# A change to a kernel

A Trainium2 kernel in raw Bass. Each change is traced through the code before it is run; then its result is given, and at the end why.

## The inputs

From the reference program:

~~~python
D_MODEL = 2048
BATCH = 1
SEQ = 256
DEPTH = 2
N_MIXERS = 4
DEEPNORM_ALPHA = (2.0 * DEPTH) ** 0.25
DEEPNORM_BETA = (8.0 * DEPTH) ** -0.25
LN_EPS = 1e-5
D_FF = 4 * D_MODEL
NEG_INF = -1e30
LRU_WIDTH = D_MODEL
LRU_BLOCKS = 8
LRU_BLOCK_W = LRU_WIDTH // LRU_BLOCKS
CONV_WIDTH = 4
LRU_C = 8.0
ATTN_HEAD_DIM = 128
ATTN_HEADS = D_MODEL // ATTN_HEAD_DIM
MOBA_BLOCK = 256
MOBA_TOPK = 3
MOBA_Q_CHUNK = 16
ROPE_THETA = 500000.0
ROPE_DIM = ATTN_HEAD_DIM // 4
RWKV_HEAD_DIM = 64
RWKV_HEADS = D_MODEL // RWKV_HEAD_DIM
RWKV_DECAY_LORA = 96
RWKV_AAA_LORA = 96
RWKV_GATE_LORA = 256
RWKV_LNX_EPS = 64e-5
POOL_WINDOWS = (2, 4, 8, 16)
POOL_GROUPS = len(POOL_WINDOWS)
POOL_GROUP_W = D_MODEL // POOL_GROUPS
kernel_name = "hybrid_rglru_moba_rwkv7_pool_deepnorm"
~~~

The reference program's inputs, by name, type and shape:

~~~text
x: float32 [1, 256, 2048]
ln_g: float32 [2, 2, 2048]
ln_b: float32 [2, 2, 2048]
mlp_w1: float32 [2, 2048, 8192]
mlp_w2: float32 [2, 8192, 2048]
rg_w_in: float32 [1, 2048, 4096]
rg_conv_w: float32 [1, 4, 2048]
rg_conv_b: float32 [1, 2048]
rg_gate_a_w: float32 [1, 8, 256, 256]
rg_gate_a_b: float32 [1, 8, 256]
rg_gate_x_w: float32 [1, 8, 256, 256]
rg_gate_x_b: float32 [1, 8, 256]
rg_lambda: float32 [1, 2048]
rg_w_out: float32 [1, 2048, 2048]
moba_w_qkv: float32 [1, 2048, 6144]
moba_w_out: float32 [1, 2048, 2048]
rwkv_mu: float32 [0, 6, 2048]
rwkv_w_rkv: float32 [0, 3, 2048, 2048]
rwkv_w0: float32 [0, 2048]
rwkv_w_w1: float32 [0, 2048, 96]
rwkv_w_w2: float32 [0, 96, 2048]
rwkv_a0: float32 [0, 2048]
rwkv_a_w1: float32 [0, 2048, 96]
rwkv_a_w2: float32 [0, 96, 2048]
rwkv_g_w1: float32 [0, 2048, 256]
rwkv_g_w2: float32 [0, 256, 2048]
rwkv_k_k: float32 [0, 2048]
rwkv_k_a: float32 [0, 2048]
rwkv_r_k: float32 [0, 32, 64]
rwkv_lnx_g: float32 [0, 2048]
rwkv_lnx_b: float32 [0, 2048]
rwkv_w_out: float32 [0, 2048, 2048]
pool_w: float32 [0, 4, 512, 512]
pool_scale: float32 [0, 2048]
~~~

## The kernel

This version passes the check below. Parts that the changes do not touch are left out, as marked.

~~~python
from contextlib import ExitStack
import numpy as np
import concourse.bass as bass
from concourse import mybir
F32 = mybir.dt.float32
F32R = mybir.dt.float32r
ALU = mybir.AluOpType
ACT = mybir.ActivationFunctionType
AX_X = mybir.AxisListType.X
P = 128
T = 256
D = 2048
NC = D // P
HALVES = T // P
GROUP = 4
NG = NC // GROUP
COLS = GROUP * P
KCH = 2
BLOCKS = NC // KCH
BLK = KCH * COLS
STAGE = 4
SPLITS = 8
AHEAD = 7
D_FF = 8192
SLABS = D_FF // D
# ... lines 26 to 33 left out
QK_SCALE = 128 ** -0.5
# ... lines 35 to 37 left out
B_G = B_GATES + BLOCKS
B_RO = B_G + NG * BLOCKS
B_MLP0 = B_RO + NG * BLOCKS
B_QKV = B_MLP0 + 2 * SLABS * NG * BLOCKS
B_MO = B_QKV + 3 * NG * BLOCKS
B_MLP1 = B_MO + NG * BLOCKS
B_END = B_MLP1 + 2 * SLABS * NG * BLOCKS
SLAB_BLOCKS = 2 * NG * BLOCKS
T_U, T_G, T_RO, T_MLP0, T_MO, T_MLP1 = 0, 4, 8, 12, 44, 48
R_X, R_CONV, R_RO, R_LN0, R_SQ0, R_LN1, R_ATT, R_LN2, R_SQ1 = 0, 8, 16, 24, 32, 64, 72, 80, 88
LATE = AHEAD + BLOCKS - 1
START = AHEAD + 2
NEXT = LATE + 3
STEPS = 2 * NG
# ... lines 52 to 57 stand in the diff
def build_trunk(nc, x, ln_g, ln_b, mlp_w1, mlp_w2, rg_w_in, rg_conv_w, rg_conv_b, rg_gate_a_w,
                rg_gate_a_b, rg_gate_x_w, rg_gate_x_b, rg_lambda, rg_w_out, moba_w_qkv, moba_w_out,
                rope, out):
    with ExitStack() as ctx:
        def sb(name, shape, dt=F32):
            return ctx.enter_context(nc.sbuf_tensor(name, shape, dt))
        def sem(name):
            return ctx.enter_context(nc.semaphore(name))
        xin = sb("xin", [P, NC, 2, T], F32R)
        hid = sb("hid", [P, NC, 2, T], F32R)
        gate = sb("gate", [P, NC * T])
        f1 = sb("f1", [P, NC * T])
        f2 = sb("f2", [P, NC * T])
        f3 = sb("f3", [P, NC * T])
        wst = sb("wst", [P, STAGE, BLK])
        wh = sb("wh", [P, SPLITS, BLK], F32R)
        wl = sb("wl", [P, SPLITS, BLK], F32R)
        prm = sb("prm", [P, 256])
        ident = sb("ident", [P, P])
# ... lines 77 to 83 left out
        tok = sb("tok", [P, 3, HALVES])
        stat = sb("stat", [P, 4, 8])
        ps = ctx.enter_context(nc.psum_tensor("ps", [P, 8, 512], F32))
        u3 = f1[:, :].rearrange("p (c t) -> p c t", t=T)
        r3 = f2[:, :].rearrange("p (c t) -> p c t", t=T)
        i3 = f3[:, :].rearrange("p (c t) -> p c t", t=T)
        acc = gate[:, :].rearrange("p (c t) -> p c t", t=T)
        qg = f3[:, 0:1024].rearrange("p (c t) -> p c t", t=T)
        kg = f3[:, 1024:2048].rearrange("p (c t) -> p c t", t=T)
        vg = f3[:, 2048:3072].rearrange("p (a n) -> p a n", a=HALVES)
        rot = f3[:, 3072:4096].rearrange("p (c t) -> p c t", t=T)
        sqr = f2[:, 0:1024].rearrange("p (q n) -> p q n", q=GROUP)
        quad = f2[:, 1024:2048].rearrange("p (i n) -> p i n", i=GROUP)
# ... lines 97 to 102 stand in the diff
        diag = f2[:, 0:4 * P].rearrange("p (h k n) -> p h k n", h=HALVES, k=2)
        norm_t = f3[:, :].rearrange("p (c t) -> p c t", t=T)
        std, rstd, shift = tok[:, 0, :], tok[:, 1, :], tok[:, 2, :]
        stage_full = [sem(f"stage_full{s}") for s in range(STAGE)]
        first_half = sem("first_half")
        first_hi = sem("first_hi")
# ... lines 109 to 112 left out
        wl_done = sem("wl_done")
        mm_done = sem("mm_done")
        pair_ready = sem("pair_ready")
        psum_free = sem("psum_free")
# ... lines 117 to 126 left out
        hl_copied = sem("hl_copied")
# ... lines 128 to 142 left out
        prepped = sem("prepped")
# ... lines 144 to 158 left out
        h0_ready = sem("h0_ready")
        qk_link = sem("qk_link")
        qk_ready = sem("qk_ready")
        scores_done = sem("scores_done")
        att_link = sem("att_link")
        bias_ready = sem("bias_ready")
# ... lines 165 to 172 stand in the diff
        out_link = sem("out_link")
        q_ready = sem("q_ready")
        out_shift = sem("out_shift")
        diag_ready = sem("diag_ready")
        out_sum = sem("out_sum")
        out_act = sem("out_act")
        out_done = sem("out_done")
# ... lines 180 to 185 stand in the diff
            return ps[:, 4 + k % 4, :].rearrange("p (c t) -> p c t", t=T)
        def cols_of(w, first):
            return w.rearrange("(b k p) n -> b p k n", k=KCH, p=P)[:, :, :, bass.ds(first, COLS)]
        block = ctx.enter_context(nc.Block())
        @block.sync
        def _(sp):
            def load_block(src, kb, b):
                slot = kb % STAGE
                if b is not None:
                    sp.wait_ge(wl_done, b - (STAGE - 1))
                sp.dma_start(wst[:, slot, :].rearrange("p (k n) -> p k n", k=KCH), src)\
                  .then_inc(stage_full[slot], 16)
            def load_turn(w, col, b, also={}):
                col = sp.snap(col)
                src = cols_of(w, col)
                for kb in range(BLOCKS):
                    if kb in also:
                        also[kb]()
                    load_block(src[kb], kb, b + kb)
# ... lines 205 to 207 left out
            for kb in range(BLOCKS):
                pair = slice(kb * KCH * P, (kb + 1) * KCH * P)
                sp.dma_start(res[:, :, pair], x_src[:, :, pair]).then_inc(x_loaded[kb], 16)
# ... lines 211 to 234 left out
            for g in range(NG):
                cols = slice(g * COLS, (g + 1) * COLS)
# ... lines 237 to 247 left out
            def load_mlp(layer, b0, sq0, free):
                w2 = mlp_w2[layer].rearrange("(s r) n -> s r n", r=D)
                def squares_out(s, t):
                    sp.wait_ge(psum_free, free + s * (2 * NG) + t + 1)
                    for i in range(GROUP):
                        sp.dma_start(to_quad[i], sqr[i * 32:(i + 1) * 32, :, :]).then_inc(sq_out, 16)
                def squares_back(s, t):
                    sp.wait_ge(sq_out, (sq0 + s * NG + t + 1) * (16 * GROUP))
                    sp.dma_start(quad, by_quad.rearrange("p (i n) -> p i n", i=GROUP)).then_inc(sq_back, 16)
                def load_w2(s, t, b):
                    slab = sp.snap(s + 0)
                    col = sp.snap(t * COLS)
                    for kb in range(BLOCKS):
                        src = w2[bass.ds(slab, 1), kb * KCH * P:(kb + 1) * KCH * P, bass.ds(col, COLS)]
                        load_block(src.rearrange("s (k p) n -> p (s k) n", p=P), kb, b + kb)
                def load_w2_pair(s, b, also):
                    slab = sp.snap(s + 0)
                    for n, (t, kb) in enumerate(W2_ORDER):
                        if n in also:
                            also[n]()
                        src = w2[bass.ds(slab, 1), kb * KCH * P:(kb + 1) * KCH * P, t * COLS:(t + 1) * COLS]
                        load_block(src.rearrange("s (k p) n -> p (s k) n", p=P), n, b + n)
                with sp.Fori(0, SLABS) as s:
                    def squares(t):
                        return {2: lambda: squares_out(s, t), 3: lambda: squares_back(s, t)}
                    with sp.Fori(0, 2) as t:
                        load_turn(mlp_w1[layer], s * D + t * COLS, b0 + s * SLAB_BLOCKS + t * BLOCKS)
                    for t in range(2, NG):
                        load_turn(mlp_w1[layer], s * D + t * COLS, b0 + s * SLAB_BLOCKS + t * BLOCKS, squares(t - 2))
                    bw = b0 + NG * BLOCKS + s * SLAB_BLOCKS
                    load_w2_pair(s, bw, {**squares(2), **{BLOCKS + n: f for n, f in squares(3).items()}})
                    with sp.Fori(2, NG) as t:
# ... lines 280 to 291 stand in the diff
                for g in range(1, NG):
                    sp.wait_ge(out_done, h * (NG - 1) + g)
                    cols = slice(g * COLS, (g + 1) * COLS)
                    sp.dma_start(out[0, h * P:(h + 1) * P, cols], res[:, h, cols]).then_inc(stored, 16)
            sp.wait_ge(stored, 16 * HALVES * NG)
        @block.gpsimd
        def _(pool):
            pool.memset(ident[:, :], 0.0).then_inc(consts, 1)
            pool.memset(ones[:, :], 1.0 / D).then_inc(consts, 1)
# ... lines 301 to 308 left out
            for n in range(3):
                for g in (2, 3):
                    cols = slice(g * COLS, (g + 1) * COLS)
                    pool.wait_ge(ln_inv, 2 * n + 1)
                    pool.tensor_scalar(res[:, 0, cols], res[:, 0, cols], mv[:, 0, 0:1], rstd[:, 0:1],
                                       ALU.subtract, ALU.mult).then_inc(z_pool, 1)
        @block.tensor
        def _(pe):
            one_by_one = [(n, low) for n in range(GROUP) for low in range(2)]
            by_twos = [(n, low) for m in range(0, GROUP, 2) for low in range(2) for n in (m, m + 1)]
            def turn(src, half, b, ready, between={}, halved=False):
                dst = banks(half)
                for kb in range(BLOCKS):
                    if kb in between:
                        between[kb]()
                    pe.wait_ge(pair_ready, ready + (kb + 1))
                    if halved and kb == 0:
                        pe.wait_ge(first_lo, 1)
                    else:
                        pe.wait_ge(wl_done, b + kb + 1)
                    for c in range(kb * KCH, (kb + 1) * KCH):
                        if halved and c == 1:
                            pe.wait_ge(wl_done, 1)
                        s = c // KCH % SPLITS
                        for n, low in (by_twos if kb == 0 else one_by_one):
                            w = slice(c % KCH * COLS + n * P, c % KCH * COLS + (n + 1) * P)
                            if low:
                                mm = pe.matmul(dst[:, n, 0:T], wl[:, s, w], src[:, c, 0, :],
                                               start=False, stop=(c == NC - 1))
                            else:
                                pe.matmul(dst[:, n, :], wh[:, s, w], src[:, c, :, :], start=(c == 0), stop=False)
                    mm.then_inc(mm_done, 1)
            def token_step(src, half, a, c, part, low, at=None):
                s = (c // KCH if at is None else at) % SPLITS
                w = slice(c % KCH * COLS, (c % KCH + 1) * COLS)
                return pe.matmul(banks(half)[:, a, :], src[:, c, part, a * P:(a + 1) * P],
                                 (wl if low else wh)[:, s, w], start=(c == 0 and part + low == 0),
                                 stop=(c == NC - 1 and low == 1))
            def token_turn(src, half, b, ready):
                for kb in range(BLOCKS):
                    pe.wait_ge(pair_ready, ready + (kb + 1))
                    pe.wait_ge(wl_done, b + kb + 1)
                    for c in range(kb * KCH, (kb + 1) * KCH):
                        for part, low in ((0, 0), (1, 0), (0, 1)):
                            for a in range(HALVES):
                                mm = token_step(src, half, a, c, part, low)
# ... lines 355 to 434 left out
            def token_pair(src, b, ready, free):
                for j in range(2):
                    pe.wait_ge(psum_free, free + (j - 1))
                    token_turn(src, j, b + j * BLOCKS, ready)
# ... lines 439 to 474 left out
            def begun_turn(n, b, ready):
                for kb in range(BLOCKS):
                    if kb >= BEGUN:
                        pe.wait_ge(h0_ready, NG * n + kb // 2 + 1)
                    pe.wait_ge(pair_ready, ready + (kb + 1))
                    pe.wait_ge(wl_done, b + kb + 1)
                    for c in range(kb * KCH, (kb + 1) * KCH):
                        s = c // KCH % SPLITS
                        for m, low in (by_twos if kb == BEGUN else one_by_one):
                            w = slice(c % KCH * COLS + m * P, c % KCH * COLS + (m + 1) * P)
                            if low:
                                mm = pe.matmul(ps[:, m, 0:T], wl[:, s, w], xin[:, c, 0, :],
                                               start=False, stop=(c == NC - 1))
                            elif kb < BEGUN:
                                pe.matmul(half_of(ps[:, m, :], 1), wh[:, s, w], xin[:, c, :, P:T],
                                          start=False, stop=False)
                            else:
                                pe.matmul(ps[:, m, :], wh[:, s, w], xin[:, c, :, :], start=False, stop=False)
                    mm.then_inc(mm_done, 1)
            def begun_token_turn(n, b, ready):
                for kb in range(BLOCKS):
                    if kb >= BEGUN:
                        pe.wait_ge(h0_ready, NG * n + kb // 2 + 1)
                    pe.wait_ge(pair_ready, ready + (kb + 1))
                    pe.wait_ge(wl_done, b + kb + 1)
                    for c in range(kb * KCH, (kb + 1) * KCH):
                        for part, low in ((0, 0), (1, 0), (0, 1)):
                            for a in range(HALVES):
                                if a or low or kb >= BEGUN:
                                    mm = token_step(xin, 0, a, c, part, low)
                    mm.then_inc(mm_done, 1)
            def output_sums(free):
                pe.wait_ge(psum_free, free + 1)
# ... lines 508 to 511 left out
                for h in range(HALVES):
                    pe.wait_ge(diag_ready, 2 * h + 2)
                    pe.matmul(ps[:, h, :], diag[:, h, 0, :], res[:, h, 0:COLS], start=False, stop=False)
                    pe.matmul(ps[:, h, :], diag[:, h, 1, :], gain_row[:, 0:COLS], start=False, stop=True)\
                      .then_inc(out_sum, 1)
            def last_pair(b, ready, free, n):
                pe.wait_ge(psum_free, free - 1)
                token_turn(hid, 0, b, ready)
                pe.wait_ge(psum_free, free)
                last_token_turn(b + BLOCKS, ready, n)
                if n == 3:
# ... lines 523 to 530 stand in the diff
                pe.wait_ge(psum_free, free)
# ... lines 532 to 548 stand in the diff
                               ready_h + s * (2 * NG), free + NG + s * (2 * NG) + 2)
                def w1(s):
                    with pe.Fori(0, NG // 2) as h:
                        token_pair(xin, b0 + s * SLAB_BLOCKS + h * (2 * BLOCKS), ready_x, free + s * (2 * NG) + h * 2)
                w2(0)
                with pe.Fori(1, SLABS - 1) as s:
                    w1(s)
                    w2(s)
                s = SLABS - 1
                w1(s)
                out = b0 + NG * BLOCKS + s * SLAB_BLOCKS
                free_out = free + NG + s * 2 * NG
                w2_pair(s)
# ... lines 562 to 614 stand in the diff
        def _(act):
            def split_hi(b, turn_no, off):
                slot = off % STAGE
                act.wait_ge(stage_full[slot], turn_no * (16 * BLOCKS // STAGE) + 16 * (off // STAGE + 1))
                if not (isinstance(b, int) and b + off < SPLITS):
                    act.wait_ge(mm_done, b + (off - (SPLITS - 1)))
                act.activation(wh[:, off % SPLITS, :], wst[:, slot, :], ACT.Copy).then_inc(wh_done, 1)
            def splits(b, turn_no, lo=AHEAD, hi=AHEAD + BLOCKS):
                for off in range(lo, hi):
                    split_hi(b, turn_no, off)
            def take_hl(half, b, dst, done):
                act.wait_ge(mm_done, b + BLOCKS)
                act.activation(dst, banks(half)[:, :, T:2 * T], ACT.Copy).then_inc(done, 1)
            first = cols_of(rg_w_in[0], D)
            for q, landed in enumerate((first_half, stage_full[0])):
                act.dma_start(wst[:, 0, q * COLS:(q + 1) * COLS], first[0, :, q, :]).then_inc(landed, 16)
            act.dma_start(wst[:, 1, :].rearrange("p (k n) -> p k n", k=KCH), first[1]).then_inc(stage_full[1], 16)
            act.wait_ge(consts, 3)
            act.activation(eps[:, :], ones[:, 0:1], ACT.Copy, scale=LN_EPS * D).then_inc(eps_ready, 1)
            for k in range(BLOCKS):
                act.wait_ge(xt_done, k + 1)
                act.activation(xin[:, k * KCH:(k + 1) * KCH, 0, :], xt_bank(k), ACT.Copy).then_inc(xt_hi, 1)
                if k == 0:
                    for q, (landed, done) in enumerate(((first_half, first_hi), (stage_full[0], wh_done))):
                        act.wait_ge(landed, 16)
                        act.activation(wh[:, 0, q * COLS:(q + 1) * COLS], wst[:, 0, q * COLS:(q + 1) * COLS],
                                       ACT.Copy).then_inc(done, 1)
                else:
                    split_hi(0, 0, k)
            def conv_hi_part(g):
                act.wait_ge(conv_link, (g + 1) * (CONV - 1))
                rows = slice(g * GROUP, (g + 1) * GROUP)
                act.activation(hid[:, rows, 0, :], acc[:, rows, :], ACT.Copy).then_inc(conv_hi, 1)
            def conv_start(g):
                act.wait_ge(psum_free, T_U + g + 1)
                for c in range(g * GROUP, (g + 1) * GROUP):
                    tap = C_CONVW + (CONV - 1) * NC + c
                    ins = act.activation(acc[:, c, :], u3[:, c, :], ACT.Identity,
                                         scale=prm[:, tap:tap + 1], bias=prm[:, C_CONVB + c:C_CONVB + c + 1])
# ... lines 654 to 668 left out
            for gt in range(4):
                splits(B_GATES, B_GATES // BLOCKS, AHEAD + 2 * gt, AHEAD + 2 * gt + 1)
                act.wait_ge(mm_done, B_GATES + 2 * gt + 2)
                dst, bias = ((r3, C_BA), (i3, C_BX))[gt % 2]
# ... lines 673 to 704 left out
            for t in range(NG):
                b, no = B_G + t * BLOCKS, B_G // BLOCKS + t
# ... lines 707 to 718 left out
            def norm_value(n, h, g):
                bank = 6 + g % 2 if h == 0 else 4 + g
                act.wait_ge(xt_done, STEPS * (n + 1) + h * NG + g + 1)
                for q in range(GROUP):
                    c = g * GROUP + q
                    gain, bias = C_LNG + n * NC + c, C_LNB + n * NC + c
                    ins = act.activation(norm_t[:, c, h * P:(h + 1) * P], ps[:, bank, q * P:(q + 1) * P], ACT.Identity,
                                         scale=prm[:, gain:gain + 1], bias=prm[:, bias:bias + 1])
# ... lines 727 to 732 left out
            def last_pair(b, no, n):
                splits(b, no, START, NEXT - 1)
                b, no = b + BLOCKS, no + 1
                if n == 2:
                    act.wait_ge(prepped, NG * (n + 1))
                    for dst, src in ((gain_row, ln_g), (bias_row, ln_b)):
                        act.dma_start(dst, src[1, 0:1, :].to_broadcast([P, D])).then_inc(rows_loaded, 16)
                act.wait_ge(ln_var, 2 * n + 1)
                act.activation(std[:, 0:1], mv[:, 0, 1:2], ACT.Sqrt, bias=eps[:, 0:1]).then_inc(ln_root, 1)
# ... lines 742 to 749 left out
                act.activation(std[:, 1:2], mv[:, 1, 1:2], ACT.Sqrt, bias=eps[:, 0:1]).then_inc(ln_root, 1)
                if n == 3:
                    output_half(1)
                    for h in range(HALVES):
                        act.wait_ge(out_sum, h + 1)
                        act.activation(res[:, h, 0:COLS], ps[:, h, :], ACT.Copy).then_inc(out_act, 1)
                        act.wait_ge(out_act, h + 1)
                        act.dma_start(out[0, h * P:(h + 1) * P, 0:COLS], res[:, h, 0:COLS]).then_inc(stored, 16)
                    return
                norm_value(n, 0, 3)
                for g in range(NG):
                    norm_value(n, 1, g)
                    if g >= 1:
# ... lines 763 to 770 stand in the diff
                    act.wait_ge(sq_turned, sq + s * NG + t + 1)
                    act.activation(hid[:, t * GROUP:(t + 1) * GROUP, 0, :], sq_t, ACT.Copy).then_inc(sq_hi, 1)
                def w1_turns(s):
                    for t in range(NG):
                        b, no = b0 + s * SLAB_BLOCKS + t * BLOCKS, b0 // BLOCKS + s * (2 * NG) + t
                        splits(b, no, START, START + 1)
# ... lines 777 to 779 left out
                        act.wait_ge(mm_done, b + BLOCKS)
                        if t:
                            act.wait_ge(sq_turned, sq + s * NG + t)
                        for a in range(HALVES):
                            by_part = sqr.rearrange("p q (c a r) -> p a c q r", c=GROUP, a=HALVES)[:, a]
                            by_col = banks(t % 2)[:, a, :].rearrange("p (c q r) -> p c q r", c=GROUP, q=GROUP)
                            act.activation(by_part, by_col, ACT.Relu).then_inc(sq_relu, 1)
                        splits(b, no, LATE, NEXT)
                def w2_turns(s, last):
                    for t in range(last):
                        b, no = b0 + NG * BLOCKS + s * SLAB_BLOCKS + t * BLOCKS, b0 // BLOCKS + NG + s * (2 * NG) + t
# ... lines 791 to 798 left out
                if n == 3:
                    act.wait_ge(prepped, NG * (n + 1))
                    for dst, src in ((gain_row, ln_g), (bias_row, ln_b)):
                        act.dma_start(dst, src[1, 1:2, :].to_broadcast([P, D])).then_inc(rows_loaded, 16)
                w1_turns(s)
                w2_turns(s, 2)
                out = b0 + NG * BLOCKS + s * SLAB_BLOCKS + 2 * BLOCKS
# ... lines 806 to 840 stand in the diff
        def _(dve):
            def split_lo(b, off):
                dve.wait_ge(wh_done, b + (off + 1))
                if not (isinstance(b, int) and b + off < SPLITS):
                    dve.wait_ge(mm_done, b + (off - (SPLITS - 1)))
                dve.tensor_tensor(wl[:, off % SPLITS, :], wst[:, off % STAGE, :], wh[:, off % SPLITS, :],
                                  ALU.subtract).then_inc(wl_done, 1)
            def splits(b, lo=AHEAD, hi=AHEAD + BLOCKS):
                for off in range(lo, hi):
                    split_lo(b, off)
# ... lines 851 to 853 left out
            for k in range(BLOCKS):
                rows = slice(k * KCH, (k + 1) * KCH)
                dve.wait_ge(xt_hi, k + 1)
                dve.tensor_tensor(xin[:, rows, 1, :], xt_bank(k), xin[:, rows, 0, :], ALU.subtract)\
                   .then_inc(pair_ready, 1)
# ... lines 859 to 866 left out
            links = [0]
# ... lines 868 to 982 left out
            def cols_for(g):
                return slice(g * COLS, (g + 1) * COLS)
            def prepare(n, g):
                if n < 0:
                    dve.wait_ge(x_again[g], 16)
                    dve.tensor_scalar(res[:, :, cols_for(g)], res[:, :, cols_for(g)], ALPHA, None, ALU.mult)\
                       .then_inc(prepped, 1)
                else:
                    dve.wait_ge(rows_loaded, 32 * (n + 1))
                    dve.wait_ge(xt_done, STEPS * (n + 2))
                    dve.scalar_tensor_tensor(
                        out=res[:, :, cols_for(g)], in0=res[:, :, cols_for(g)], scalar=ALPHA,
                        in1=gain_row[:, cols_for(g)].unsqueeze(1).to_broadcast([P, HALVES, COLS]),
                        op0=ALU.mult, op1=ALU.mult).then_inc(res_link, 1)
                    dve.wait_ge(res_link, NG * n + g + 1)
                    dve.scalar_tensor_tensor(
                        out=res[:, :, cols_for(g)],
                        in0=bias_row[:, cols_for(g)].unsqueeze(1).to_broadcast([P, HALVES, COLS]), scalar=ALPHA,
                        in1=res[:, :, cols_for(g)], op0=ALU.mult, op1=ALU.add).then_inc(prepped, 1)
            def add_turn(half, b, cols):
                dve.wait_ge(mm_done, b + BLOCKS)
                dve.tensor_tensor(res[:, :, cols], res[:, :, cols], banks(half)[:, 0:HALVES, :], ALU.add)\
                   .then_inc(psum_free, 1)
            def statistics(g, free):
                dve.wait_ge(psum_free, free)
                for h in range(HALVES):
                    dve.bn_stats(bnst[:, h, g, :], res[:, h, cols_for(g)]).then_inc(ln_stat, 1)
            def last_turn(b, free, n):
# ... lines 1011 to 1034 left out
                def split_norm(h, g):
                    rows, cols = slice(g * GROUP, (g + 1) * GROUP), slice(h * P, (h + 1) * P)
# ... lines 1037 to 1040 left out
                    low = dve.tensor_tensor(xin[:, rows, 1, cols], norm_t[:, rows, cols], xin[:, rows, 0, cols],
# ... lines 1042 to 1046 left out
                def finish(h):
# ... lines 1048 to 1056 left out
                    for g in range(1, NG):
                        dve.wait_ge(out_link, (NG - 1) * h + g)
                        dve.scalar_tensor_tensor(out=res[:, h, cols_for(g)], in0=res[:, h, cols_for(g)],
                                                 scalar=rstd[:, h:h + 1], in1=bias_row[:, cols_for(g)],
                                                 op0=ALU.mult, op1=ALU.add).then_inc(out_done, 1)
# ... lines 1062 to 1080 left out
                    z(1, g0)
                split_norm(1, 0)
                split_norm(1, 1)
                splits(b, BLOCKS + 4, BLOCKS + 5)
                split_norm(1, 2)
                splits(b, BLOCKS + 5, BLOCKS + 6)
# ... lines 1087 to 1095 stand in the diff
                        last_turn(b, free + t, n)
                        return
                    splits(b, START, LATE)
                    dve.wait_ge(prepped, NG * n + t + 1)
                    add_turn(t % 2, b, cols_for(t))
                    splits(b, LATE, NEXT if t < NG - 2 else NEXT - 1)
                    statistics(t, free + t + 1)
            def mlp(b0, sq, free, n):
# ... lines 1104 to 1107 left out
                def squares_lo(s, t):
                    rows = slice(t * GROUP, (t + 1) * GROUP)
                    dve.wait_ge(sq_hi, sq + s * NG + t + 1)
                    dve.tensor_tensor(hid[:, rows, 1, :], sq_t, hid[:, rows, 0, :], ALU.subtract)\
                       .then_inc(pair_ready, 2)
# ... lines 1113 to 1127 left out
                def w2_turn(s, t, b):
                    held = (W2_DONE[0] - BLOCKS, W2_DONE[1] - 2 * BLOCKS)
# ... lines 1130 to 1155 left out
                for t in range(NG):
# ... lines 1157 to 1168 left out
                    if n == 3 and t == 0:
                        dve.wait_ge(rows_loaded, 32 * 4)
                        dve.wait_ge(ln_stat, 8 * n + HALVES)
                        dve.tensor_tensor(res[:, :, cols_for(0)], res[:, :, cols_for(0)],
                                          gain_row[:, cols_for(0)].unsqueeze(1).to_broadcast([P, HALVES, COLS]),
                                          ALU.mult).then_inc(q_ready, 1)
            out_unit(B_RO, T_RO, 0)
            mlp(B_MLP0, 0, T_MLP0, 1)
            cos_t = ropet[:, 0:1, :].to_broadcast([32, GROUP, T])
# ... lines 1178 to 1191 stand in the diff
                        dve.stream_shuffle(rot[0:32, :, :], dst[0:32, :, :], swap).then_inc(qk_link, 1)
                        dve.wait_ge(qk_link, links + 2)
                        dve.tensor_tensor(rot[0:32, :, :], rot[0:32, :, :], sin_t, ALU.mult)\
                           .then_inc(qk_link, 1)
                        dve.wait_ge(qk_link, links + 3)
                        splits(b + part * BLOCKS, LATE, LATE + 1)
                        dve.tensor_tensor(dst[0:32, :, :], cosd[0:32, :, :], rot[0:32, :, :], ALU.add)\
# ... lines 1199 to 1205 stand in the diff
                                      maskt[:, :].unsqueeze(1).to_broadcast([P, GROUP, 3 * P]), ALU.add)\
                       .then_inc(att_link, 1)
                    dve.wait_ge(att_link, al + 1)
                    dve.tensor_reduce(stat[:, :, 0:1], prob[:, :, 0:P], AX_X, ALU.max)
                    dve.tensor_reduce(stat[:, :, 1:2], prob[:, :, P:3 * P], AX_X, ALU.max)\
                       .then_inc(att_link, 1)
                    dve.wait_ge(att_link, al + 2)
                    dve.tensor_scalar(stat[:, :, 2:4], stat[:, :, 0:2], -QK_SCALE, None, ALU.mult)\
                       .then_inc(bias_ready, 1)
                    splits(bv, AHEAD + 3, AHEAD + 4)
# ... lines 1216 to 1232 stand in the diff
_INS = ["x", "ln_g", "ln_b", "mlp_w1", "mlp_w2", "rg_w_in", "rg_conv_w", "rg_conv_b", "rg_gate_a_w",
        "rg_gate_a_b", "rg_gate_x_w", "rg_gate_x_b", "rg_lambda", "rg_w_out", "moba_w_qkv", "moba_w_out"]
def rope_table():
    inv = np.float32(500000.0) ** (-np.arange(0, 32, 2, dtype=np.float32) / np.float32(32))
    ang = np.arange(T, dtype=np.float32)[None, :] * inv.astype(np.float32)[:, None]
    cos, sin = np.cos(ang).astype(np.float32), np.sin(ang).astype(np.float32)
# ... lines 1239 to 1255 left out
~~~

## The check

Each version is built for the chip and then run in the instruction-level simulator with its race detector on. The run must end, and the outputs must be finite and agree with the reference within bounds. A version can fail by a data race, a semaphore race, a deadlock, NaN or inf, wrong values, a read of memory that it has not written, or a refusal by the build. The simulator fills memory that was never written with NaN and refuses most reads of bytes that still belong to an earlier tile.

## Change 1, to the kernel above

~~~diff
--- before.py
+++ after.py
@@ -52,6 +52,8 @@
 BEGUN = 6
 Z_DVE = NG + 2
 HELD = BLOCKS - KCH
+MOVES = 16 * GROUP * GROUP
+PV_AT = 5
 W2_ORDER = [(t, kb) for lo, hi in ((0, HELD), (HELD, BLOCKS)) for t in range(2) for kb in range(lo, hi)]
 W2_DONE = [W2_ORDER.index((t, BLOCKS - 1)) + 1 for t in range(2)]
 C_LNG, C_LNB, C_CONVW, C_CONVB, C_BA, C_BX, C_LAM = 0, 64, 128, 192, 208, 224, 240
@@ -97,6 +99,8 @@
         sq_t = f2[:, 2048:3072].rearrange("p (c t) -> p c t", t=T)
         cosd = f2[:, 3072:4096].rearrange("p (c t) -> p c t", t=T)
         prob = f2[:, 0:1536].rearrange("p (h n) -> p h n", n=3 * P)
+        prob_out = f2[:, 1536:3072].rearrange("p (q n) -> p q n", q=GROUP)
+        prob_quad = f2[:, 0:1536].rearrange("p (i n) -> p i n", i=GROUP)
         probt = f2[:, 1536:3072].rearrange("p (h n) -> p h n", n=3 * P)
         res = f1[:, :].rearrange("p (a n) -> p a n", a=HALVES)
         gain_row, bias_row = gate[:, 0:D], gate[:, D:2 * D]
@@ -165,8 +169,8 @@
         exp_done = sem("exp_done")
         p_ready = sem("p_ready")
         v_stored = sem("v_stored")
-        pt_done = sem("pt_done")
-        pt_copied = sem("pt_copied")
+        p_moved = sem("p_moved")
+        pt_ready = sem("pt_ready")
         pv_done = sem("pv_done")
         pv_hi = sem("pv_hi")
         rows_loaded = sem("rows_loaded")
@@ -180,6 +184,9 @@
         stored = sem("stored")
         by_quad = nc.dram_tensor("sq_by_quad", (P, HALVES * COLS), F32, kind="Internal").ap()
         to_quad = by_quad.rearrange("(q t) (i n) -> i t q n", q=GROUP, i=GROUP)
+        def part_moves(dst, src, of):
+            return [(dst[q * 32:(q + 1) * 32, i, :], src[i * 32:(i + 1) * 32, q, :])
+                    for i in of for q in range(GROUP)]
         def banks(half):
             return ps[:, 4 * half:4 * half + 4, :]
         def xt_bank(k):
@@ -280,12 +287,20 @@
                         load_w2(s, t, bw + t * BLOCKS)
             load_rows(0)
             load_mlp(0, B_MLP0, 0, T_MLP0)
-            with sp.Fori(0, NG) as g:
+            def move_p(g):
+                sp.wait_ge(p_ready, g + 1)
+                for dst, src in part_moves(prob_quad, prob_out, (0, 1)):
+                    sp.dma_start(dst, src).then_inc(p_moved, 16)
+            for g in range(NG):
                 for part in range(3):
-                    load_turn(moba_w_qkv[0], part * D + g * COLS,
-                              B_QKV + (3 * g + part) * BLOCKS)
+                    load_turn(moba_w_qkv[0], part * D + g * COLS, B_QKV + (3 * g + part) * BLOCKS,
+                              {BLOCKS - 1: lambda: move_p(g - 1)} if g and part == 0 else {})
             load_rows(1)
-            with sp.Fori(0, NG) as t:
+            for n, (t, kb) in enumerate(W2_ORDER):
+                if n == BLOCKS - 1:
+                    move_p(NG - 1)
+                load_block(cols_of(moba_w_out[0], t * COLS)[kb], n, B_MO + n)
+            with sp.Fori(2, NG) as t:
                 load_turn(moba_w_out[0], t * COLS, B_MO + t * BLOCKS)
             load_mlp(1, B_MLP1, SLABS * NG, T_MLP1)
             for h in range(HALVES):
@@ -523,8 +538,34 @@
                     output_sums(free)
                     return
                 begin_with_first_half(n, b + 2 * BLOCKS, free + 2)
+            def weighted(g):
+                pe.wait_ge(pt_ready, g + 1)
+                pe.wait_ge(v_stored, g + 1)
+                for h in range(GROUP):
+                    o_ap = banks(g % 2)[:, 2 + h // 2, (h % 2) * T:(h % 2 + 1) * T]
+                    pe.matmul(o_ap, vg[:, 0, h * P:(h + 1) * P], probt[:, h, 0:2 * P], start=True, stop=False)
+                    mm = pe.matmul(o_ap[:, P:T], vg[:, 1, h * P:(h + 1) * P], probt[:, h, 2 * P:3 * P],
+                                   start=False, stop=True)
+                mm.then_inc(pv_done, 1)
+            def held_pair(src, b, ready, free, between={}):
+                for n, (t, kb) in enumerate(W2_ORDER):
+                    if n in between:
+                        between[n]()
+                    if kb == 0:
+                        pe.wait_ge(psum_free, free + t - 1)
+                    pe.wait_ge(pair_ready, ready + (kb + 1))
+                    pe.wait_ge(wl_done, b + n + 1)
+                    for c in range(kb * KCH, (kb + 1) * KCH):
+                        for part, low in ((0, 0), (1, 0), (0, 1)):
+                            for a in range(HALVES):
+                                mm = token_step(src, t, a, c, part, low, n)
+                    mm.then_inc(mm_done, 1)
             def out_unit(b, ready, free, n):
-                token_pair(hid, b, ready, free)
+                if n == 2:
+                    held_pair(hid, b, ready, free, {0: lambda: pe.wait_ge(bias_ready, NG),
+                                                     PV_AT: lambda: weighted(NG - 1)})
+                else:
+                    token_pair(hid, b, ready, free)
                 last_pair(b + 2 * BLOCKS, ready, free + 2, n)
             def mlp(b0, ready_x, ready_h, free, n):
                 begun_token_turn(n - 1, b0, ready_x)
@@ -532,17 +573,8 @@
                 token_turn(xin, 1, b0 + BLOCKS, ready_x)
                 token_pair(xin, b0 + 2 * BLOCKS, ready_x, free + 2)
                 def w2_pair(s):
-                    b = b0 + NG * BLOCKS + s * SLAB_BLOCKS
-                    for n, (t, kb) in enumerate(W2_ORDER):
-                        if kb == 0:
-                            pe.wait_ge(psum_free, free + NG + s * (2 * NG) + t - 1)
-                        pe.wait_ge(pair_ready, ready_h + s * (2 * NG) + (kb + 1))
-                        pe.wait_ge(wl_done, b + n + 1)
-                        for c in range(kb * KCH, (kb + 1) * KCH):
-                            for part, low in ((0, 0), (1, 0), (0, 1)):
-                                for a in range(HALVES):
-                                    mm = token_step(hid, t, a, c, part, low, n)
-                        mm.then_inc(mm_done, 1)
+                    held_pair(hid, b0 + NG * BLOCKS + s * SLAB_BLOCKS, ready_h + s * (2 * NG),
+                              free + NG + s * (2 * NG))
                 def w2(s):
                     w2_pair(s)
                     token_pair(hid, b0 + NG * BLOCKS + s * SLAB_BLOCKS + 2 * BLOCKS,
@@ -562,53 +594,31 @@
                 last_pair(out + 2 * BLOCKS, ready_h + s * (2 * NG), free_out + 2, n)
             out_unit(B_RO, R_RO, T_RO, 0)
             mlp(B_MLP0, R_LN0, R_SQ0, T_MLP0, 1)
-            for it in range(NG // 2):
-                for j in range(2):
-                    g = it * 2 + j
-                    X, Y = banks(j), banks(1 - j)
-                    b = B_QKV + it * (6 * BLOCKS) + j * (3 * BLOCKS)
-                    if g == 0:
-                        begun_turn(1, b, R_LN1)
-                    else:
-                        turn(xin, j, b, R_LN1)
-                    pe.wait_ge(pair_ready, it * 4 + (2 * j + R_ATT))
-                    turn(xin, 1 - j, b + BLOCKS, R_LN1)
-                    pe.wait_ge(qk_ready, it * 4 + 2 * j + 1)
-                    for kb in range(BLOCKS):
-                        if kb == BLOCKS // 2:
-                            pe.wait_ge(qk_ready, it * 4 + 2 * j + 2)
-                            for h in range(GROUP):
-                                pe.matmul(Y[:, h, 0:P], qg[:, h, 0:P], kg[:, h, 0:P], start=True, stop=True)
-                                mm = pe.matmul(Y[:, h, P:3 * P], qg[:, h, P:T], kg[:, h, :],
-                                               start=True, stop=True)
-                            mm.then_inc(scores_done, 1)
-                        pe.wait_ge(wl_done, b + 2 * BLOCKS + kb + 1)
-                        s = kb % SPLITS
-                        for kk in range(KCH):
-                            c = kb * KCH + kk
-                            w = slice(kk * COLS, (kk + 1) * COLS)
+            for g in range(NG):
+                j = g % 2
+                X, Y = banks(j), banks(1 - j)
+                b = B_QKV + 3 * g * BLOCKS
+                if g == 0:
+                    begun_turn(1, b, R_LN1)
+                else:
+                    pe.wait_ge(bias_ready, g)
+                    turn(xin, j, b, R_LN1, {PV_AT: lambda: weighted(g - 1)})
+                pe.wait_ge(pair_ready, R_ATT + 2 * g)
+                turn(xin, 1 - j, b + BLOCKS, R_LN1)
+                pe.wait_ge(qk_ready, 2 * g + 1)
+                for kb in range(BLOCKS):
+                    if kb == BLOCKS // 2:
+                        pe.wait_ge(qk_ready, 2 * g + 2)
+                        for h in range(GROUP):
+                            pe.matmul(Y[:, h, 0:P], qg[:, h, 0:P], kg[:, h, 0:P], start=True, stop=True)
+                            mm = pe.matmul(Y[:, h, P:3 * P], qg[:, h, P:T], kg[:, h, :], start=True, stop=True)
+                        mm.then_inc(scores_done, 1)
+                    pe.wait_ge(wl_done, b + 2 * BLOCKS + kb + 1)
+                    for c in range(kb * KCH, (kb + 1) * KCH):
+                        for part, low in ((0, 0), (1, 0), (0, 1)):
                             for a in range(HALVES):
-                                tok = slice(a * P, (a + 1) * P)
-                                pe.matmul(X[:, a, :], xin[:, c, 0, tok], wh[:, s, w], start=(c == 0), stop=False)
-                                pe.matmul(X[:, a, :], xin[:, c, 1, tok], wh[:, s, w], start=False, stop=False)
-                                mm = pe.matmul(X[:, a, :], xin[:, c, 0, tok], wl[:, s, w], start=False,
-                                               stop=(c == NC - 1))
-                        mm.then_inc(mm_done, 1)
-                    pe.wait_ge(p_ready, g + 1)
-                    for h in range(GROUP):
-                        for k in range(3):
-                            mm = pe.transpose(Y[:, h, k * P:(k + 1) * P], prob[:, h, k * P:(k + 1) * P],
-                                              ident[:, :])
-                        mm.then_inc(pt_done, 1)
-                    pe.wait_ge(v_stored, g + 1)
-                    for h in range(GROUP):
-                        pe.wait_ge(pt_copied, it * (2 * GROUP) + j * GROUP + h + 1)
-                        o_ap = X[:, 2 + h // 2, (h % 2) * T:(h % 2 + 1) * T]
-                        pe.matmul(o_ap, vg[:, 0, h * P:(h + 1) * P], probt[:, h, 0:2 * P],
-                                  start=True, stop=False)
-                        mm = pe.matmul(o_ap[:, P:T], vg[:, 1, h * P:(h + 1) * P], probt[:, h, 2 * P:3 * P],
-                                       start=False, stop=True)
-                    mm.then_inc(pv_done, 1)
+                                mm = token_step(xin, j, a, c, part, low)
+                    mm.then_inc(mm_done, 1)
             out_unit(B_MO, R_ATT, T_MO, 2)
             mlp(B_MLP1, R_LN2, R_SQ1, T_MLP1, 3)
         @block.scalar
@@ -763,8 +773,11 @@
                         splits(b, no, BLOCKS + 5 + g, BLOCKS + 6 + g)
             def out_unit(b0, n):
                 act.activation(tok[:, 1, 0:1], eps[:, 0:1], ACT.Sqrt)
-                for j in range(2):
-                    splits(b0 + j * BLOCKS, b0 // BLOCKS + j, START, NEXT)
+                splits(b0, b0 // BLOCKS, START, LATE)
+                if n == 2:
+                    weighted_hi(NG - 1)
+                splits(b0, b0 // BLOCKS, LATE, NEXT)
+                splits(b0 + BLOCKS, b0 // BLOCKS + 1, START, NEXT)
                 last_pair(b0 + 2 * BLOCKS, b0 // BLOCKS + 2, n)
             def mlp(b0, sq, n):
                 def squares_hi(s, t):
@@ -806,35 +819,37 @@
                 last_pair(out, out // BLOCKS, n)
             out_unit(B_RO, 0)
             mlp(B_MLP0, 0, 1)
-            with act.Fori(0, NG // 2) as it:
-                for j in range(2):
-                    g = it * 2 + j
-                    b = B_QKV + it * (6 * BLOCKS) + j * (3 * BLOCKS)
-                    no = B_QKV // BLOCKS + it * 6 + j * 3
-                    for part, dst in enumerate((qg, kg)):
-                        splits(b + part * BLOCKS, no + part, START, LATE)
-                        take_hl((j, 1 - j)[part], b + part * BLOCKS, dst, hl_copied)
-                        splits(b + part * BLOCKS, no + part, LATE, NEXT)
-                    bv, nv = b + 2 * BLOCKS, no + 2
-                    splits(bv, nv, START, AHEAD + 4)
-                    act.wait_ge(bias_ready, g + 1)
-                    for h in range(GROUP):
-                        for a, cols in enumerate((slice(0, P), slice(P, 3 * P))):
-                            ex = act.activation(prob[:, h, cols], prob[:, h, cols], ACT.Exp, scale=QK_SCALE,
-                                                bias=stat[:, h, 2 + a:3 + a], accum_out=stat[:, h, 4 + a:5 + a])
-                    ex.then_inc(exp_done, 1)
-                    splits(bv, nv, AHEAD + 4, LATE)
-                    act.wait_ge(mm_done, bv + BLOCKS)
-                    act.activation(vg, banks(j)[:, 0:2, :], ACT.Copy).then_inc(v_stored, 1)
-                    for h in range(GROUP):
-                        act.wait_ge(pt_done, it * (2 * GROUP) + j * GROUP + h + 1)
-                        act.activation(probt[:, h, :], banks(1 - j)[:, h, 0:3 * P], ACT.Copy)\
-                           .then_inc(pt_copied, 1)
-                    act.wait_ge(pv_done, g + 1)
-                    act.activation(hid[:, bass.ds(g * GROUP, GROUP), 0, :],
-                                   banks(j)[:, 2:4, :].rearrange("p b (c t) -> p (b c) t", t=T),
-                                   ACT.Copy).then_inc(pv_hi, 1)
-                    splits(bv, nv, LATE, NEXT)
+            def move_p(g):
+                act.wait_ge(p_ready, g + 1)
+                for dst, src in part_moves(prob_quad, prob_out, (2, 3)):
+                    act.dma_start(dst, src).then_inc(p_moved, 16)
+            def weighted_hi(g):
+                act.wait_ge(pv_done, g + 1)
+                act.activation(hid[:, g * GROUP:(g + 1) * GROUP, 0, :],
+                               banks(g % 2)[:, 2:4, :].rearrange("p b (c t) -> p (b c) t", t=T),
+                               ACT.Copy).then_inc(pv_hi, 1)
+            for g in range(NG):
+                j = g % 2
+                b, no = B_QKV + 3 * g * BLOCKS, B_QKV // BLOCKS + 3 * g
+                for part, dst in enumerate((qg, kg)):
+                    splits(b + part * BLOCKS, no + part, START, LATE)
+                    if g and part == 0:
+                        weighted_hi(g - 1)
+                    take_hl((j, 1 - j)[part], b + part * BLOCKS, dst, hl_copied)
+                    splits(b + part * BLOCKS, no + part, LATE, NEXT)
+                bv, nv = b + 2 * BLOCKS, no + 2
+                splits(bv, nv, START, AHEAD + 4)
+                act.wait_ge(bias_ready, g + 1)
+                for h in range(GROUP):
+                    for a, cols in enumerate((slice(0, P), slice(P, 3 * P))):
+                        ex = act.activation(prob[:, h, cols], prob[:, h, cols], ACT.Exp, scale=QK_SCALE,
+                                            bias=stat[:, h, 2 + a:3 + a], accum_out=stat[:, h, 4 + a:5 + a])
+                ex.then_inc(exp_done, 1)
+                splits(bv, nv, AHEAD + 4, LATE)
+                act.wait_ge(mm_done, bv + BLOCKS)
+                act.activation(vg, banks(j)[:, 0:2, :], ACT.Copy).then_inc(v_stored, 1)
+                move_p(g)
+                splits(bv, nv, LATE, NEXT)
             out_unit(B_MO, 2)
             mlp(B_MLP1, SLABS * NG, 3)
         @block.vector
@@ -1087,9 +1102,39 @@
                 split_norm(0, 3)
                 split_norm(1, 3)
                 splits(b, BLOCKS + 6, BLOCKS + 9)
+            def turn_p(g):
+                dve.wait_ge(p_moved, MOVES * (g + 1))
+                dve.transpose(f2[:, 1536:3072].rearrange("p (b i t) -> p i b t", i=GROUP, t=32),
+                              prob_quad.rearrange("p i (b r) -> p i b r", r=32)).then_inc(pt_ready, 1)
+            def weighted_lo(g):
+                rows = slice(g * GROUP, (g + 1) * GROUP)
+                dve.wait_ge(pv_hi, g + 1)
+                dve.tensor_tensor(hid[:, rows, 1, :],
+                                  banks(g % 2)[:, 2:4, :].rearrange("p b (c t) -> p (b c) t", t=T),
+                                  hid[:, rows, 0, :], ALU.subtract).then_inc(pair_ready, 2)
             def out_unit(b0, free, n):
+                held = (W2_DONE[0] - BLOCKS) if n == 2 else 0
                 for t in range(NG):
                     b = b0 + t * BLOCKS
+                    if n == 2 and t == 0:
+                        splits(b, START, START + 1)
+                        turn_p(NG - 1)
+                        prepare(n - 1, t)
+                        splits(b, START + 1, LATE)
+                        weighted_lo(NG - 1)
+                        splits(b, LATE, LATE + held)
+                        dve.wait_ge(prepped, NG * n + t + 1)
+                        add_turn(0, b + held, cols_for(t))
+                        statistics(t, free + t + 1)
+                        continue
+                    if n == 2 and t == 1:
+                        prepare(n - 1, t)
+                        splits(b, LATE + held - BLOCKS, LATE)
+                        dve.wait_ge(prepped, NG * n + t + 1)
+                        add_turn(1, b, cols_for(t))
+                        splits(b, LATE, NEXT)
+                        statistics(t, free + t + 1)
+                        continue
                     prepare(n - 1, t)
                     if t == NG - 1:
                         dve.wait_ge(prepped, NG * n + t + 1)
@@ -1178,14 +1223,19 @@
             sin_t = ropet[:, 1:2, :].to_broadcast([32, GROUP, T])
             swap = [k ^ ROPE_HALF for k in range(32)]
             dve.wait_ge(consts, 6)
-            with dve.Fori(0, NG // 2) as it:
-                for j in range(2):
-                    g = it * 2 + j
-                    b = B_QKV + it * (6 * BLOCKS) + j * (3 * BLOCKS)
+            for g in range(NG):
+                    j = g % 2
+                    b = B_QKV + 3 * g * BLOCKS
                     for part, dst in enumerate((qg, kg)):
-                        splits(b + part * BLOCKS, START, LATE)
-                        links = it * 12 + 6 * j + 3 * part
-                        n = it * 4 + 2 * j + part
+                        if g and part == 0:
+                            splits(b, START, START + 1)
+                            turn_p(g - 1)
+                            splits(b, START + 1, LATE)
+                            weighted_lo(g - 1)
+                        else:
+                            splits(b + part * BLOCKS, START, LATE)
+                        links = 6 * g + 3 * part
+                        n = 2 * g + part
                         add_hh((j, 1 - j)[part], dst, hl_copied, T_RO + n + 1).then_inc(qk_link, 1)
                         dve.wait_ge(qk_link, links + 1)
                         dve.tensor_tensor(cosd[0:32, :, :], dst[0:32, :, :], cos_t, ALU.mult)
@@ -1199,7 +1249,7 @@
                            .then_inc(qk_ready, 1)
                         splits(b + part * BLOCKS, LATE + 1, NEXT)
                     bv = b + 2 * BLOCKS
-                    al = it * 6 + 3 * j
+                    al = 3 * g
                     splits(bv, START, AHEAD + 3)
                     dve.wait_ge(scores_done, g + 1)
                     dve.tensor_tensor(prob, banks(1 - j)[:, :, 0:3 * P],
@@ -1216,17 +1266,15 @@
                     dve.wait_ge(exp_done, g + 1)
                     dve.reciprocal(stat[:, :, 6:8], stat[:, :, 4:6]).then_inc(att_link, 1)
                     dve.wait_ge(att_link, al + 3)
-                    dve.tensor_tensor(prob[:, :, 0:P], prob[:, :, 0:P],
-                                      stat[:, :, 6:7].to_broadcast([P, GROUP, P]), ALU.mult)
-                    dve.tensor_tensor(prob[:, :, P:3 * P], prob[:, :, P:3 * P],
-                                      stat[:, :, 7:8].to_broadcast([P, GROUP, 2 * P]), ALU.mult)\
-                       .then_inc(p_ready, 1)
+                    by_part = prob_out.rearrange("p q (h k r) -> p k h q r", k=3, r=32)
+                    for k in range(3):
+                        a = min(k, 1)
+                        ins = dve.tensor_tensor(by_part[:, k],
+                                                prob[:, :, k * P:(k + 1) * P].rearrange("p h (q r) -> p h q r", r=32),
+                                                stat[:, :, 6 + a:7 + a].unsqueeze(2)
+                                                .to_broadcast([P, GROUP, GROUP, 32]), ALU.mult)
+                    ins.then_inc(p_ready, 1)
                     splits(bv, AHEAD + 4, LATE)
-                    dve.wait_ge(pv_hi, g + 1)
-                    rows = bass.ds(g * GROUP, GROUP)
-                    dve.tensor_tensor(hid[:, rows, 1, :],
-                                      banks(j)[:, 2:4, :].rearrange("p b (c t) -> p (b c) t", t=T),
-                                      hid[:, rows, 0, :], ALU.subtract).then_inc(pair_ready, 2)
                     splits(bv, LATE, NEXT)
             out_unit(B_MO, T_MO, 2)
             mlp(B_MLP1, SLABS * NG, T_MLP1, 3)
~~~

### Trace

1. Hunks in order.
- Constants: `MOVES = 16*GROUP*GROUP` = 256, `PV_AT = 5`.
- Views on f2: `prob_out` columns 1536:3072, `prob_quad` 0:1536 (the bytes of `prob`); `probt` keeps 1536:3072 (the bytes of `prob_out`).
- Semaphores: `pt_done` and `pt_copied` go; `p_moved` and `pt_ready` come.
- `part_moves`: SBUF to SBUF block moves.
- SP: `move_p` for i = 0, 1; the QKV loop is unrolled; the first two MO turns load in `W2_ORDER`.
- PE: `weighted`, `held_pair`; the PE transposes go.
- ACT: `weighted_hi` one turn later, `move_p` for i = 2, 3.
- DVE: `turn_p`, `weighted_lo`, a held `out_unit`, and normalising into `prob_out`.

2. Does the transposition compute P transposed? DVE writes `prob_out[p, q, (h k r)]` = prob[p, h, k*128+q*32+r]. The input is viewed `p h (q r)` to shape [P,4,4,32]; the output `by_part[:, k]` is p h q r. The move sets quad[q*32+t, i, (h k r)] = out[i*32+t, q, (h k r)]: key block q on the partitions, query block i in the free dimension. A 32x32 block transpose then gives, at partition q*32+r, query t, for block b=(h,k). The output view `p (b i t) -> p i b t` places it at b*128+i*32+t, so probt[:, h, k*128+query] at partition key. Here b = 12, and 12*4*32 = 1536. The values agree, and query i*32+t is complete.

3. Is the `turn_p` transpose legal? Its input is [128,4,12,32], its output `p i b t` has strides 32, 128, 1 and the same shape. The Trainium skill (VectorE page) says the Vector transpose works in 32x32 blocks in SBUF. With the innermost run at 32, each block is a whole run and each order matches. Three free dimensions is within the 4-D form. The dtype is F32; that the builder takes it is not settled by the printed lines, and `by_part[:, k]` with three free dimensions [h,q,r] is likewise within bounds. The scalar broadcast [P,4,1,1] to [P,4,4,32] comes from `stat[:, :, 6+a:7+a].unsqueeze(2)`, whose shape [P,4,1,1] is right.

4. Segments by k: k=0 is the lower query half against keys 0:128; k=1, 2 are the upper half against keys 0:256. Statistic 6 serves k=0 and 7 serves k=1, 2: `a = min(k, 1)`. `weighted` multiplies vg[:,0] by probt 0:2P (queries 0:256, keys 0:128), then vg[:,1] by 2P:3P into `o_ap[:, P:T]`. That is the old arithmetic.

5. Overwriting bytes of f2. Does anything sit in 1536:3072 when `prob_out` g is written? The earlier `probt` g-1 is read by `weighted(g-1)` inside turn g's q part. DVE writes `prob_out` g after exp_done g, which follows scores_done g, an increment on PE after `weighted(g-1)`. PE completes matmuls in order, so the reads are closed. For g=0 the old user is `quad`/`sq_t`, consumed by MLP 0: ACT's reads of `sq_t` follow in the same pattern, `sq_back` was waited before its transpose, and DVE reads `sq_t` itself far earlier.

6. `prob_quad` is the `prob` area. The moves write it after `p_ready` g, incremented by the last of the three tensor_tensor operations. DVE is a strict FIFO engine, so the k=0 and k=1 reads end before the last one completes. Next, `prob` g+1 is written by DVE after scores_done g+1, later in its queue than `turn_p(g)` reading `prob_quad`. ACT's exp later waits bias_ready. The write after that read on one engine closes through `pt_ready`, PE's wait in `weighted(g)` and `scores_done` g+1, which DVE waits for.

7. `turn_p` writes `probt` over `prob_out`, which the moves read. It waits for `MOVES*(g+1)`: SP 2*4 = 8 moves, ACT 8, 16 in all, times 16 = 256. The total is full per g. Can g+1 moves fill g's count? They wait `p_ready` g+2, after `turn_p(g)` on DVE. No. In the other direction, two issuers share one semaphore, but only the full total is waited.

8. `cosd` at 3072:4096 is outside both areas. `rot` is f3 3072:4096. `vg` (f3 2048:3072) is read by `weighted(g-1)` in q part g and next written by ACT after mm_done bv of g: closed. qg and kg are rewritten in part g+1, after scores g.

9. PSUM. X=banks(j), with V in banks 0:2 of X and O in 2:4 of banks(g%2). `weighted(g-1)` writes banks(1-j)[2:4] while turn g's q goes to banks(j). The V of g-1 in banks(1-j)[0:2] was taken by `v_stored`. Scores g-1 occupied Y=banks(1-(g-1)%2)=banks(j), all four banks; the q turn of g overwrites banks(j), so it needs the DVE score read done: `pe.wait_ge(bias_ready, g)` closes it, since `bias_ready` follows the addition through att_link. V g-1 used X's banks 0,1 only, and banks 2,3 were free after the q turn of g-1 was read, which preceded its V matmuls by `qk_ready`.

10. The k turn of g writes banks(1-j), including 2:4 holding O g-1. DVE must have run `weighted_lo(g-1)`. PE waits `pair_ready >= R_ATT + 2*g`: for g=1, R_ATT+2, given by `weighted_lo(0)` with `.then_inc(pair_ready, 2)`. Closed, and ACT's read precedes through pv_hi. For g=0, R_ATT=72 stands from before.

11. Deadlock over turn q of g. PE reaches kb=5 and waits `pt_ready` g, needing `turn_p(g-1)` on DVE. DVE does `splits(b, START, START+1)`, START=9, off 9: needs wh_done b+10 and mm_done b+2. Before it, the previous NEXT=LATE+3=17 covers offsets through 16, that is the next turn's 0..8 with BLOCKS=8 and LATE=14. PE at kb=5 has mm_done b+5 and needs wl_done b+6 afterwards: offsets 0..8 are staged. `turn_p` needs p_moved.

12. SP issues `move_p(g-1)` before block kb=7 of turn g. What do the loads before it wait? Load b+6 waits `wl_done, b+6-3` = b+3, met by DVE's previous splits through b+8. Block b+8 is needed by DVE's preceding `splits(bv, LATE, NEXT)`, which reaches offset 16 = turn g's off 8, before `turn_p`. SP loads offset 7 after `move_p(g-1)`, which waits `p_ready` g, already incremented before those splits. No cycle. ACT `move_p(g)` waits p_ready g+1: DVE increments after exp_done and before its `splits(bv, AHEAD+4, LATE)`, needing only ACT exp. ACT splits 11..13 before it wait mm_done, and PE V blocks move on. ACT's `splits(bv, LATE, NEXT)` follow; off 16 waits mm_done b'+1, with b' the next turn, and PE kb=0 runs.

13. ACT in turn g: splits 9..13 of b before `weighted_hi`. Off 13 waits mm_done b+6, so PE must pass kb=5, hence `pt_ready`, hence DVE `turn_p` after off 9: wh 9 is written by ACT off 9 waiting mm_done b+2. Off 12 needs stage slot 0, loaded after wl_done b+9: DVE off 8 done. Off 13 needs wl_done b+10 = off 9 done, before `turn_p`. PE passes, mm_done b+6 arrives, and DVE does offs 10..13 then `weighted_lo`. pv_done comes at PE kb=5. No cycle.

14. MO. `held_pair` n=5 runs `weighted(3)`, and out columns of hid chunks 12..15 (kb 6, 7) are held: HELD=8-2=6. `W2_ORDER`: t0 kb0..5, t1 kb0..5, t0 6,7, t1 6,7. W2_DONE = [14,16], so held=6. t=1's first matmul at n=6 writes banks(1), and O 3 is in banks(1)[2:4], while token turns write only `[:, a, :]`, banks 0,1: no overlap. V 3 is in banks(1)[0:2], read before `v_stored`, waited in `weighted`. t=0 writes banks(0)[0:2], where scores 3 were: `bias_ready, NG` closes that. Its pair_ready threshold is R_ATT+kb+1: kb=5 needs 78, given by weighted_lo(2) (72+6); kb=6 needs 79, from `weighted_lo(3)`. PE n=5 and 6..11 need 78 at most.

15. DVE in MO t=0: off 9, `turn_p(3)`, `prepare(1,0)`, offs 10..13, `weighted_lo(3)`, offs 14..19, `add_turn(0, b+6)` waiting mm_done b+14 = W2_DONE[0]. Off 19 needs mm_done b+12: PE reaches 12. At t=1: b+8 with offsets LATE-2=12..13, that is b+20, 21, following b+19. `add_turn(1, b+8)` waits b+16. Then 14..16 reach b+24. Contiguous. ACT: offs 9..13, `weighted_hi(3)`, then 14..16, 17..: off b+21 waits mm_done b+14, needing no DVE add. PE's next wait on `psum_free`, `free - 1` in `last_pair`, comes after. The SP W2 load at n=7 calls `move_p(3)`; n then reaches 15 and continues at turn 2.

16. `prepare(1, t)` waits rows_loaded 64 from `load_rows(1)`, which SP issues before `move_p(3)`. Its body is left out. gain/bias rows live in gate, not f2. If it waits on something after `turn_p(3)` there would be a cycle, but the printed passing order already placed it before all MO loads.

17. `held` in DVE for t≥2 is unused. `psum_free` in `held_pair` uses free+t-1: T_MO=44 gives 43, 44. The QKV psum_free increments T_RO+n+1 end at 36+8=44 (T_MLP0=12+32=44 shows the base is outside the visible `add_hh` argument), and t=1 waits 44, the old `token_pair` threshold (j-1). Its last two matmuls in the pair carry no further wait and need none.

18. Late binding: `lambda: move_p(g - 1)` and `lambda: weighted(g - 1)` run inside the same iteration, so g is current. `lambda: pe.wait_ge(bias_ready, NG)` is constant. In DVE the names `links` and `n` are assigned in the loop before each use, as before.

19. The riskiest access is `turn_p` overwriting `prob_out` while moves of two queues read it, closed by `dve.wait_ge(p_moved, MOVES * (g + 1))`. The next risk is the Vector transpose over a four-dimensional fp32 pattern, which no printed line contradicts. Nothing found fails, so the version is expected to pass, with the remaining doubt on that transpose and the unseen lines.

Verdict before the run: it passes the check (chance of passing: 77 in 100).

### Result

The version passed the check. It also gave the right result on a Trainium2 chip.

## Why change 1 passed

A near version failed with a data race:

~~~text
PsumBankConflict: PSUM bank conflict (core 0): PE WRITE(ps) and the earlier DVE READ(ps) both use PSUM bank 0, partitions 0-31, and nothing orders them: the earlier instruction is DVE instruction #804 and engine PE is only synchronized with DVE instructions through #802.
Prior Instruction I-14977 : DVE TensorTensor wait:S[scores_done]>=4 out=[dt.float32@f2_set:[[4096, 128], [1, 1536]]] in=[dt.float32@ps_set:[[4096, 128], [512, 4], [1, 384]], dt.float32@maskt_set:[[384, 128], [0, 4], [1, 384]]] op=AluOpType.add  update:S[att_link]++1
[cut]
~~~

From that version to this one:

~~~diff
--- before.py
+++ after.py
@@ -563,5 +563,6 @@
             def out_unit(b, ready, free, n):
                 if n == 2:
-                    held_pair(hid, b, ready, free, {PV_AT: lambda: weighted(NG - 1)})
+                    held_pair(hid, b, ready, free, {0: lambda: pe.wait_ge(bias_ready, NG),
+                                                     PV_AT: lambda: weighted(NG - 1)})
                 else:
                     token_pair(hid, b, ready, free)
~~~

The easiest break was bank reuse at the start of the second output product. Scores 3 lie in `banks(1 - j)` with j = 1, so banks 0 to 3. DVE reads them in the `prob` addition that waits `scores_done` >= 4. `held_pair` then starts writing `banks(0)[:, a, :]`, banks 0 and 1.

Its printed waits do not cover that read. `psum_free` 43 dates from the first MLP. `pair_ready` 73 was met earlier. `wl_done` b+1 and b+2 are bv's offsets 8 and 9, which DVE splits before the addition; only b+3, offset 10, comes after it.

The old code was covered because PE waited `p_ready` and then `pt_copied` before leaving each group. The change moves those waits away, and `pt_ready` now comes only at n = 5. The line `0: lambda: pe.wait_ge(bias_ready, NG)` restores the order: `bias_ready` follows the addition through `att_link`.

Without it the near version failed on exactly this: PE write, bank 0, against DVE #804, with PE synchronized only through #802 (the offset 8 split). The rule is in the message and on the Trainium skill's PSUM page: two engines on one bank and quadrant must be ordered.

The trace in hindsight. The forecast was right. Step 14 decided it with "`bias_ready, NG` closes that", and step 9 did the same for turns within the loop.

Step 17 is false: "The QKV psum_free increments T_RO+n+1 end at 36+8=44". `T_RO` is 8 and n ends at 7, so the value is 16, and it is passed to `add_hh` beside `hl_copied`. The 44 is `T_MLP0` 12 plus 32, reached before QKV, so `psum_free` cannot guard the scores.

Step 5 for g = 0 rests on left-out lines and on "the same pattern"; step 16 rests on the left-out `load_rows`. The simulator pass settles step 3's doubt about the fp32 transpose pattern for the build, and the correct chip result supports it there.

To carry over. When a raw Bass change delays or removes PE work between a DVE read of PSUM and the next matmul into that bank, list the waits that went with it. Check by number that a remaining wait names an increment issued after the read, since weight-split counts running several blocks ahead may not.
